# A change to a kernel

A Trainium2 kernel in raw Bass. Each change is traced through the code before it is run; then its result is given, and at the end why.

## The inputs

From the reference program:

~~~python
D_MODEL = 2048
BATCH = 1
SEQ = 256
DEPTH = 1
HEAD_DIM = 64
Q_CHUNK = 128
A_CONFIGS = ((128, 1), (512, 4), (2048, 16))
N_A_GROUPS = len(A_CONFIGS)
A_HEADS_PER_GROUP = 4
A_HEADS = N_A_GROUPS * A_HEADS_PER_GROUP
A_BLOCK = 128
B_HEADS = 8
MOBA_BLOCK = 256
MOBA_TOPK = 3
C_KV_HEADS = 3
C_GROUP = 4
C_HEADS = C_KV_HEADS * C_GROUP
CMP_STRIDE = 16
CMP_LEN = 2 * CMP_STRIDE
CMP_HIDDEN = 128
SLC_BLOCK = 64
SLC_TOPN = 16
WIN = 512
FORCE_SCORE = 1e9
N_HEADS = A_HEADS + B_HEADS + C_HEADS
MIX_WIDTH = N_HEADS * HEAD_DIM
A_WIDTH = 3 * A_HEADS * HEAD_DIM
B_WIDTH = 3 * B_HEADS * HEAD_DIM
C_Q_WIDTH = C_HEADS * HEAD_DIM
C_KV_WIDTH = 6 * C_KV_HEADS * HEAD_DIM
C_GATE_WIDTH = 3 * C_HEADS
IN_WIDTH = A_WIDTH + B_WIDTH + C_Q_WIDTH + C_KV_WIDTH + C_GATE_WIDTH
D_FF = 5632
CONV_WIDTH = 3
N_BUCKETS = 32
T5_MAX_DIST = 2048
EPS = 1e-6
NEG = -1e30
Q_SCALE = HEAD_DIM ** -0.5
PLE_DIM = 256
RMS_EPS = 1e-6
N_HEADS_2 = 16
QK_NOPE_DIM = 128
QK_ROPE_DIM = 64
Q_BLOCK = 128
def setup_inputs(seed=0):
    out = dict(first_inputs(seed))
    for name, value in second_inputs(seed + 1).items():
        if name != "x":
            out[name + "_2"] = value
    return out
def setup_inputs(seed=0):
    import zlib
    import numpy as np
    out = dict(_drawn_inputs(seed))
    spreads = {}
    factors = {'b_gate_2': 8.0,
     'q_norm_2': 4.885,
     'kv_norm_2': 3.661,
     'b_rg_a_2': 64.0,
     'b_rg_x_2': 63.598,
     'ple_norm_2': 25.015,
     'conv_b_2': 5.594,
     'ffn_norm_2': 2.708}
    for name, (base, spread) in spreads.items():
        noise = np.random.default_rng([zlib.crc32(name.encode()), seed]).standard_normal(out[name].shape)
        drawn = base * np.exp(spread * noise) if base else spread * noise
        out[name] = __import__('jax').numpy.asarray(drawn.astype(out[name].dtype))
    for name, factor in factors.items():
        out[name] = (out[name] * factor).astype(out[name].dtype)
    return out
~~~

## The kernel

This version passes the check below. Parts that the changes do not touch are left out, as marked.

~~~python
import concourse.bass as bass
from concourse import mybir
from contextlib import ExitStack
S = 256
NRAW = 5
NSPL = 4
COLS = 1024
UD = 1536
NEG = -1e30
LOW = -3.0e38
VEC = [("norm_attn", 16), ("norm_mlp", 16), ("norm_final", 16), ("attn_norm_2", 16), ("q_norm_2", 6),
       ("kv_norm_2", 4), ("ffn_norm_2", 16), ("ple_norm_2", 16), ("final_norm_2", 16), ("conv_w", 264),
# ... lines 13 to 23 left out
class Engine:
    def __init__(self, sem):
        self.sem, self.q, self.n, self.seen = sem, [], 0, {}
    def __call__(self, fn, waits=(), sig=True):
        self.q.append((self.fresh(waits), fn, (self.sem, 1) if sig else None))
        self.n += 1 if sig else 0
        return (self.sem, self.n) if sig else None
    def dma(self, fn, chan, waits=()):
        chan.n += 16
        self.q.append((self.fresh(waits), fn, (chan.sem, 16)))
        return (chan.sem, chan.n)
    def wait(self, waits):
        self.q.append((self.fresh(waits), None, None))
# ... lines 37 to 43 left out
    def last(self):
        return (self.sem, self.n) if self.n else None
    def play(self, eng):
        for waits, fn, inc in self.q:
            for sem, val in waits:
                eng.wait_ge(sem, val)
# ... lines 50 to 53 left out
class Chan:
    def __init__(self, sem):
        self.sem, self.n = sem, 0
class Buf:
    def __init__(self, ap, chan=None):
        self.ap, self.chan, self.free, self.busy = ap, chan, [], False
class Ring:
    def __init__(self, bufs):
        self.bufs, self.i = bufs, 0
    def next(self):
        b = self.bufs[self.i % len(self.bufs)]
        self.i += 1
        return b
def program(nc, D, out):
# ... lines 68 to 75 left out
    XT = tiled(keep("XT", 16 * S))
    HH, HL = tiled(keep("HH", 16 * S, f32r)), tiled(keep("HL", 16 * S, f32r))
# ... lines 78 to 83 left out
    def sem(name):
        if name not in sems:
            sems[name] = base.enter_context(nc.semaphore(name))
        return sems[name]
    def walk(plan, run):
        P, A, V, G, SP = (Engine(sem(f"s_{n}")) for n in ("pe", "act", "dve", "pool", "sp"))
        raw = Ring([Buf(raw_sb[:, i * COLS:(i + 1) * COLS], Chan(sem(f"s_w{i}"))) for i in range(NRAW)])
# ... lines 91 to 93 left out
        PP, PS, PT, PO = Ring(bank[0:2]), Ring(bank[2:4]), Ring(bank[4:6]), Ring(bank[6:8])
# ... lines 95 to 105 left out
        def allocator(stack):
            def alloc(cols, dt=fp32):
                names[0] += 1
                t = stack.enter_context(nc.sbuf_tensor(f"t{run}_{names[0]}", [128, cols], dt))
                return t[:, :]
            return alloc
        def tiles(ap):
            return ap.rearrange("p (k t) -> p k t", t=S)
# ... lines 114 to 118 left out
        def mm(o, l, r, start, stop, waits=(), sig=False):
            return P(lambda e: e.matmul(o, lhsT=l, rhs=r, start=start, stop=stop), waits, sig)
        def tr(o, i, waits=(), sig=False):
            idn = cc("ident")
            return P(lambda e: e.transpose(o, i, idn), waits, sig)
        def act(o, i, f, waits=(), **kw):
            return A(lambda e: e.activation(o, i, f, **kw), waits)
        def tt(o, a, b, op, waits=()):
            return V(lambda e: e.tensor_tensor(o, a, b, op), waits)
        def ts(o, a, s1, s2, op0, op1=None, waits=()):
            if op1 is None:
                return V(lambda e: e.tensor_scalar(o, a, s1, None, op0), waits)
            return V(lambda e: e.tensor_scalar(o, a, s1, s2, op0, op1), waits)
        def stt(o, a, s, b, op0, op1, waits=()):
            return V(lambda e: e.scalar_tensor_tensor(out=o, in0=a, scalar=s, in1=b, op0=op0, op1=op1), waits)
        def red(o, i, op, waits=(), **kw):
            return V(lambda e: e.tensor_reduce(o, i, AX, op, **kw), waits)
        def recip(o, i, waits=()):
            return V(lambda e: e.reciprocal(o, i), waits)
        def vcopy(o, i, waits=()):
            return V(lambda e: e.tensor_copy(o, i), waits)
        def vset(o, v, waits=()):
            return V(lambda e: e.memset(o, v), waits)
        flip = [0]
        def copy(o, i, waits):
            flip[0] ^= 1
            if flip[0]:
                return act(o, i, ACT.Copy, waits)
            return vcopy(o, i, waits)
        def halves(hi, lo, src, waits, pool=False):
            t = act(hi, src, ACT.Copy, waits)
            if pool:
                return G(lambda e: e.tensor_tensor(lo, src, hi.bitcast(fp32), ALU.subtract), [t])
            return tt(lo, src, hi.bitcast(fp32), ALU.subtract, [t])
# ... lines 153 to 185 left out
        def piece(src, cut=True, view=None, after=()):
            n = src.free_size()
            parts = src.shape[0]
            listed.append((src, view or (lambda ap: ap[0:parts, 0:n]), list(after), cut))
            if plan is None:
                return (spr.bufs[0] if cut else raw.bufs[0]), None
            if at["split"] <= at["use"]:
                pump()
            got = ready[at["use"]]
            at["use"] += 1
            return got
        def done(buf, tok):
            pump()
            buf.free, buf.busy = [tok], False
        THREE = ((0, 0), (0, 1), (1, 0))
        def go(gen):
            for _ in gen:
                pass
        def linT(srcs, rhs, rhs_toks, n, evac, ks=None):
            ps = PP.next()
            o = ps.ap[:, 0:S]
            kt = sum(s.free_size() // 128 for s in srcs)
            ks = ks or range(kt)
            k = 0
            for src in srcs:
                b, ld = piece(src)
                for j in range(src.free_size() // 128):
                    last = j == src.free_size() // 128 - 1
                    for a, c in THREE:
                        end = last and (a, c) == THREE[-1]
                        tok = mm(o, b.ap[a][:, j * 128:(j + 1) * 128], rhs[c][:, ks[k], :], k == 0 and a + c == 0,
                                 k == kt - 1 and (a, c) == THREE[-1],
                                 [ld, rhs_toks[ks[k]]] + (ps.free if k == 0 else []), end)
                    k += 1
                done(b, tok)
                if k == kt:
                    ps.free = evac(n, o, tok)
                yield
        def linN(srcs, lhs, lhs_toks, cols, evac, pool=()):
# ... lines 225 to 227 left out
            for n, src in enumerate(srcs):
                b, ld = piece(src, 2 if n in pool else True)
# ... lines 230 to 248 left out
        class Squares:
# ... lines 250 to 252 left out
            def add(self, tok):
# ... lines 254 to 259 left out
        def rmsnorm(src, gain, nkt, toks, NT, pair=None, dst=None, after=(), first=0, sums=None, then=None):
# ... lines 261 to 270 left out
            def second_half():
                k, o, b, th = wait.pop(0)
# ... lines 273 to 275 left out
            for k in range(nkt):
# ... lines 277 to 283 left out
                if pair is not None:
                    wait.append((k, o, b, act(pair[0][:, k, :], o, ACT.Copy, [out_t[k]] + list(after))))
# ... lines 286 to 289 left out
            while wait:
# ... lines 291 to 297 left out
        def softmax(job, SB, small):
            nk = (job["i"] + 1) * 128
            c = small.next()
            parts, scale = job["parts"], job.get("scale", 1.0)
# ... lines 302 to 312 left out
            if len(parts) == 1:
                t = ts(c.ap[:, 3:4], c.ap[:, 0:1], -scale, None, ALU.mult, waits=[t])
# ... lines 315 to 324 left out
            for u in parts:
# ... lines 326 to 328 left out
                else:
                    u["p"] = ts(o, o, c.ap[:, 7:8], None, ALU.mult, waits=[t2])
# ... lines 331 to 352 left out
        def weave(jobs, front, back, PB, fillers, lag=2):
            todo = [list(f) + [0, None][len(f) - 2:] for f in fillers]
# ... lines 355 to 383 left out
        ch_c, ch_v, ch_b, ch_t, *ch_x = (Chan(sem(f"s_{n}")) for n in ("c", "v", "b", "t", "x0", "x1", "x2", "x3"))
        xt = []
# ... lines 386 to 391 left out
        H = (HH, HL)
        st = ExitStack()
        al = allocator(st)
# ... lines 395 to 403 left out
        NT = Ring(PB.bufs + SB.bufs[0:2])
# ... lines 405 to 418 left out
        tpe = ots[:, 1536:1536 + 1440].rearrange("p (l k n) -> p l k n", l=32, k=3)
# ... lines 420 to 431 left out
        def make_bias(head, slot, after=()):
            src = bass.AP(D["toe"].tensor, head * 384, [[1, 128], [384, 4], [1, 256]])
            s, ld = piece(src, False, lambda ap: ap.rearrange("p (h t) -> p h t", h=4), [td])
# ... lines 435 to 446 left out
        def to_q(n, slot, after=()):
# ... lines 448 to 451 left out
        def to_k(w, n, slot, after=()):
# ... lines 453 to 456 left out
        def to_v(n, at, after=()):
# ... lines 458 to 474 left out
        def compress(br):
            ps = PP.next()
            for p in range(4):
                s, ld = piece(D["cw1"][br, p], False)
# ... lines 479 to 494 left out
            else:
                t0 = vset(hidR[:, :, :, :], 0.0)
                h3 = hid.rearrange("p (k n) -> p k n", k=3)
                for g in range(4):
                    t1 = vcopy(hidR[:, :, g, 0:15], h3, [t, t0])
# ... lines 500 to 532 left out
        def compressed(i):
# ... lines 534 to 552 left out
            t = ts(dn, dn, 1e-30, None, ALU.max, waits=[t])
# ... lines 554 to 569 left out
        def front(job):
            i, nk = job["i"], (job["i"] + 1) * 128
            parts = []
# ... lines 573 to 596 left out
                for n, tile in enumerate(job["tiles"]):
                    ot[tile] = copy(oT[:, tile, :], job["ps"][n].ap[:, 0:S], [tok])
                    job["ps"][n].free = [ot[tile]]
# ... lines 600 to 615 left out
        todo = []
# ... lines 617 to 634 left out
        todo = [(make_bias(12 + 4 * q, 4 * q, room), 1) for q in range(2)]
# ... lines 636 to 656 left out
        todo = [(linT([D["w_out"][n, :, 0:768], D["w_out"][n, :, 1280:2048]], H, os_, n, residual, early), 2)
# ... lines 658 to 666 left out
        st = ExitStack()
        al = allocator(st)
# ... lines 669 to 671 left out
        NT = Ring([Buf(al(S)) for _ in range(5)])
# ... lines 673 to 679 left out
        def up(n, ffb, k, ft):
            got = []
# ... lines 682 to 692 left out
        def down(c, ffb, ft, sums=None):
            m = len(ft)
            for n in range(16):
                go(linT([D["w_down"][n, :, c * COLS:c * COLS + m * 128]], ffb.ap, ft, n, residual))
                if sums and n:
                    sums.add(xt[n - 1])
            ffb.free = [P.last()]
        before = None
# ... lines 701 to 707 left out
        sums = Squares(XT, 16)
        down(*before, sums)
        again = Squares(XT, 16, NT)
        xt = rmsnorm(XT, "norm_final", 16, xt, NT, dst=XT, sums=sums, then=again)
        ends = fence()
        st.close()
        st = ExitStack()
        al = allocator(st)
        ots = al(16 * S)
        share(3, 1, 2)
        o2, Y = tiles(ots), tiles(al(16 * S))
        st2 = ExitStack()
        al = allocator(st2)
        LH, LL = tiles(al(10 * S, f32r)), tiles(al(10 * S, f32r))
        lat = o2
        HB = Ring([Buf([tiles(al(2 * S)), tiles(al(2 * S)), al(S),
                        al(512).rearrange("p (i c) -> p i c", i=2)]) for _ in range(3)])
        kp = al(S)
        SB = Ring([Buf(al(S)) for _ in range(4)])
        PB = Ring([Buf(al(S)) for _ in range(3)])
        small = smalls(al(64), 8)
        RW = Ring([Buf(al(S), Chan(sem(f"s_r{i}"))) for i in range(2)])
        for b in RW.bufs:
            b.free = ends
        RS = Ring([Buf([al(S) for _ in range(4)]) for i in range(2)])
        RO = Ring([Buf(al(S)) for _ in range(2)])
        NT = Ring([Buf(Y[:, i, :]) for i in range(10, 16)])
        sp = [al(16) for _ in range(4)]
        n4 = rmsnorm(XT, "attn_norm_2", 16, xt, NT, pair=H, sums=again)
# ... lines 737 to 742 left out
        for n in range(6):
            go(linT(two(D["w_cq"], n), H, n4, n, f_lat(0)))
        for n in range(4):
            go(linT(two(D["w_ckv"], n), H, n4, n, f_lat(6)))
        def rope(o, dst, waits):
            sw = RO.next()
            for b in (0, 64):
                for x, y in ((b, b + 32), (b + 32, b)):
                    t = act(sw.ap[x:x + 32, :], o[y:y + 32, :], ACT.Copy, waits + sw.free)
            t2 = tt(dst, o, cc("cos"), ALU.mult, [t, t_cst])
            t = tt(sw.ap, sw.ap, cc("sin"), ALU.mult, [t])
            t = tt(dst, dst, sw.ap, ALU.add, [t, t2])
# ... lines 755 to 757 left out
        def f_kr(_, o, tok):
            kpt.append(rope(o, kp, [tok]))
            return [kpt[0]]
        go(linT(two(D["w_kr"], 0), H, n4, 0, f_kr))
# ... lines 762 to 765 left out
        t1 = ts(sp[1], sp[0], 2.0, None, ALU.add, waits=[t])
        t1 = recip(sp[1], sp[1], [t1])
        t1 = tt(sp[1], sp[1], sp[0], ALU.mult, [t1])
        t2 = tt(sp[2], sp[1], sp[1], ALU.mult, [t1])
        t2 = ts(sp[3], sp[2], 1.0 / 19, 1.0 / 17, ALU.mult, ALU.add, [t2])
        for d in (15, 13, 11, 9, 7, 5, 3, 1):
            t2 = tt(sp[3], sp[3], sp[2], ALU.mult, [t2])
            t2 = ts(sp[3], sp[3], 1.0 / d, None, ALU.add, waits=[t2])
        t2 = tt(sp[3], sp[3], sp[1], ALU.mult, [t2])
        t2 = ts(sp[3], sp[3], 16.0, None, ALU.mult, waits=[t2])
        t2 = ts(sp[0], lam, -1.0, 0.0, ALU.mult, ALU.max, [t2])
        t2 = stt(sp[3], sp[0], 8.0, sp[3], ALU.mult, ALU.add, [t2])
        t_sp = ts(sp[2], sp[3], -1.0, None, ALU.mult, waits=[t2])
        for v in (sp[2], sp[3]):
            t_sp = ts(v, v, 0.5, None, ALU.mult, waits=[t_sp])
        for v, name in zip(sp[0:2], ("b_rg_a_2", "b_rg_x_2")):
            t_sp = ts(v, vcol(name, 0, 16), 0.5, None, ALU.mult, waits=[t_sp])
        yt = [None] * 16
        def recurrent(j):
# ... lines 785 to 787 left out
            t_rw = SP.dma(lambda e: e.dma_start(rw.ap, D["w_rg"][j]), rw.chan, rw.free)
            got = []
            def f_x(n, o, tok):
                t = act(xc, o, ACT.Identity, [tok, t_vec] + sr.free, bias=vcol("conv_b_2", n),
                        scale=vcol("conv_w_2", 48 + n))
                for k in (1, 2, 3):
                    t = stt(xc[:, k:S], o[:, 0:S - k], vcol("conv_w_2", 16 * (3 - k) + n), xc[:, k:S],
                            ALU.mult, ALU.add, [t])
                got.append(t)
                return [t]
            def f_y(n, o, tok):
                y = Y[:, n, :]
                t = act(y, o, ACT.Square, [tok] + nt_read)
                t = ts(y, y, 0.044715, 1.0, ALU.mult, ALU.add, [t])
                t = tt(y, y, o, ALU.mult, [t])
                t = act(y, y, ACT.Tanh, [t], scale=0.7978845608028654)
                got.append(stt(y, y, 1.0, o, ALU.add, ALU.mult, [t]))
                return [got[-1]]
            yield from linT(two(D["w_xr"], j), H, n4, j, f_x)
            yield from linT(two(D["w_yr"], j), H, n4, j, f_y)
            t_xc, t_y = got
            ps = PP.next()
            mm(ps.ap[:, 0:S], rw.ap[:, 0:128], xc, True, True, [t_rw, t_xc] + ps.free)
            tok = mm(ps.ap[:, S:2 * S], rw.ap[:, 128:256], xc, True, True, [], True)
# ... lines 812 to 815 left out
            t_g = stt(xc, w, 1.0, xc, ALU.add, ALU.mult, [t_i, tok])
            t_t = act(w, r, ACT.Tanh, [t_r, t_g], bias=sp[3][:, j:j + 1], scale=sp[3][:, j:j + 1])
            t_a = act(r, r, ACT.Exp, [t_t], bias=sp[2][:, j:j + 1], scale=sp[2][:, j:j + 1])
            t = ts(z, w, 1.0, None, ALU.add, waits=[t_t])
            t = recip(z, z, [t])
            t = stt(w, w, 0.5, z, ALU.mult, ALU.mult, [t])
            t = act(w, w, ACT.Sqrt, [t])
            t = vset(w[:, 0:1], 0.5, [t])
            t = tt(w, w, xc, ALU.mult, [t])
            t = V(lambda e: e.tensor_tensor_scan(z, r, w, 0.0, ALU.mult, ALU.add), [t, t_a])
            yt[j] = stt(Y[:, j, :], Y[:, j, :], 0.5, z, ALU.mult, ALU.mult, [t, t_y])
            sr.free = [yt[j]]
        nt_read = []
        go(recurrent(0))
        lq = rmsnorm(lat[:, 0:6, :], "q_norm_2", 6, lt[0:6], NT, pair=Lq)
        go(recurrent(1))
        lk = rmsnorm(lat[:, 6:10, :], "kv_norm_2", 4, lt[6:10], NT, pair=Lk)
        nt_read = [P.last(), V.last()]
        go(recurrent(2))
        to = [None] * 16
        heads = {}
        def project(p):
# ... lines 838 to 840 left out
            def put(dst):
                def f(_, o, tok):
                    d["t"].append(copy(dst, o, [tok] + hb.free))
                    return [d["t"][-1]]
                return f
            def f_qp(_, o, tok):
                d["t"].append(rope(o, qp, [tok] + hb.free))
                return [d["t"][-1]]
            def f_v(i, o, tok):
                d["t"].append(copy(mv[:, i, :], o, [tok] + hb.free))
                return [d["t"][-1]]
            for j in range(2):
                yield from linT([D["w_qn"][2 * p + j]], Lq, lq, 0, put(qn[:, j, :]))
            yield from linT([D["w_qp"][p]], Lq, lq, 0, f_qp)
            for j in range(2):
                yield from linT([D["w_kn"][2 * p + j]], Lk, lk, 0, put(kn[:, j, :]))
            yield from linN([D["w_v"][p]], Lk, lk, 256, f_v)
            heads[p] = d
        def mla_front(job):
# ... lines 860 to 863 left out
            job["parts"] = [{
# ... lines 865 to 870 left out
        def mla_back(job):
            h, ps = job["h"], job["ps"]
            job["parts"][0]["ofree"] = ps.free
# ... lines 874 to 878 left out
            if job["i"] == 1:
                job["done"] = finish
# ... lines 881 to 883 left out
        for h in range(16):
            ps = PO.next()
            for i in range(2):
                jobs.append({"h": h, "i": i, "ps": ps, "scale": 192.0 ** -0.5})
        go(project(0))
        go(recurrent(3))
        go(project(1))
        todo = []
        for p in range(6):
            todo += [(recurrent(4 + 2 * p), 4), (project(2 + p), 7, 4 * p + 3, 4 * p + 8), (recurrent(5 + 2 * p), 4)]
        weave(jobs, mla_front, mla_back, PB, todo)
        fence()
        st2.close()
        st2 = ExitStack()
        al = allocator(st2)
        OQ = tiles(al(16 * S, f32r)), tiles(al(16 * S, f32r))
        YQ = tiles(al(16 * S, f32r)), tiles(al(16 * S, f32r))
        GB = Ring([Buf(nrm[:, i * S:(i + 1) * S]) for i in range(2)])
        tos, tys, tm = [None] * 16, [None] * 16, [None] * 16
        M = o2
        def f_sig(g, col):
            def f(_, o, tok):
                g.free = [act(g.ap, o, ACT.Sigmoid, [tok, t_vec] + g.free, bias=vcol("b_gate_2", col))]
                return g.free
            return f
        for n in range(16):
            tos[n] = halves(OQ[0][:, n, :], OQ[1][:, n, :], o2[:, n, :], [to[n]])
        for n in range(16):
            g = GB.next()
            def f_o(m, o, tok):
                tm[m] = tt(M[:, m, :], o, g.ap, ALU.mult, [tok, tos[m]] + g.free)
                g.free = [tm[m]]
                return [tm[m]]
            go(linT(two(D["w_ga"], n), H, n4, n, f_sig(g, n)))
            go(linT(two(D["w_attn_o"], n), OQ, tos, n, f_o))
            tys[n] = halves(YQ[0][:, n, :], YQ[1][:, n, :], Y[:, n, :], [yt[n]])
        oq_read = [P.last()]
        tms = [None] * 16
        for n in range(16):
            g = GB.next()
            def f_y2(m, o, tok):
                t = tt(g.ap, o, g.ap, ALU.mult, [tok] + g.free)
                t1 = tt(M[:, m, :], M[:, m, :], g.ap, ALU.add, [t, tm[m]])
                g.free = [t1]
                tms[m] = halves(OQ[0][:, m, :], OQ[1][:, m, :], M[:, m, :], [t1] + oq_read)
                return [t]
            go(linT(two(D["w_gr"], n), H, n4, n, f_sig(g, 16 + n)))
            go(linT(two(D["w_rnn_o"], n), YQ, tys, n, f_y2))
        sums = Squares(XT, 16)
        for n in range(16):
            go(linT(two(D["w_out_2"], n), OQ, tms, n, residual))
            if n:
                sums.add(xt[n - 1])
# ... lines 937 to 943 stand in the diff
        UT = 2048 - UD
        xn = al(2 * UT).rearrange("p (i c) -> p i c", i=2)
        acc = al(2048)
        pqs = al(16 * S)
# ... lines 948 to 954 stand in the diff
        oh = [al(256).rearrange("p (a b) -> p a b", a=16) for _ in range(2)]
        tvl, tfl = (al(32).rearrange("p (c k) -> p c k", c=2) for _ in range(2))
        til = al(32).bitcast(u32).rearrange("p (c k) -> p c k", c=2)
        bv, bf, e1 = al(16), al(32), al(32)
        bc, bd = al(16).bitcast(u32), al(32).bitcast(u32)
        hsm = al(8)
        n5 = tiles(al(UT // 128 * S))
        big = [al(2048) for _ in range(3)]
        NT = Ring([Buf(pq[:, i, :]) for i in range(5)])
        t_n5 = rmsnorm(XT, "ffn_norm_2", 16, xt, NT, pair=H, dst=n5, first=UD // 128, sums=sums)
        ch_k = Chan(sem("s_k"))
        t_sk = SP.dma(lambda e: e.dma_start(sk, D["subkeys"]), ch_k, ends)
        tpq = [None] * 16
        pq_free = [P.last(), V.last()]
        def f_pq(n, o, tok):
            tpq[n] = act(pq[:, n, :], o, ACT.Copy, [tok] + pq_free)
            return [tpq[n]]
        def to_pq(n):
            return linT(two(D["w_peer_q"], n), H, t_n5, n, f_pq)
        stored = {}
        def dense(c):
            def f(i, o, tok):
                b = ST.next()
                t = act(b.ap, o, ACT.Copy, [tok] + b.free)
                dst = D["dense"][i * 128:(i + 1) * 128, 512 * c:512 * c + 512]
                b.free = [SP.dma(lambda e: e.dma_start(dst, b.ap), b.chan, [t])]
                stored[b] = b.free[0]
                return [t]
            return linN([D["u_dense"][c, :, j:j + COLS] for j in range(0, 4 * UD, COLS)], H, t_n5, 512, f, (1, 4))
        txn = [None, None]
        def natural(i):
            pt = PT.next()
            for k in range(UT // 128):
                tok = tr(pt.ap[:, k * 128:(k + 1) * 128], n5[:, k, i * 128:(i + 1) * 128],
                         [t_n5[UD // 128 + k]] + pt.free, k == UT // 128 - 1)
            txn[i] = act(xn[:, i, :], pt.ap[:, 0:UT], ACT.Copy, [tok])
            pt.free = [txn[i]]
        def top16(vals, idx, src, n, tok):
            b = s2.next()
            w = b.ap[:, 0:n]
            t = V(lambda e: e.max(vals[:, 0:8], src), [tok])
            V(lambda e: e.max_index(idx[:, 0:8], vals[:, 0:8], src), [t])
            t = V(lambda e: e.match_replace(w, vals[:, 0:8], src, LOW), [t] + b.free)
            yield 3 * n
            t = V(lambda e: e.max(vals[:, 8:16], w), [t])
            t = V(lambda e: e.max_index(idx[:, 8:16], vals[:, 8:16], w), [t])
            b.free = [t]
            yield 2 * n
            return t
        tga, tei, tep, scored, tpart, tco = {}, {}, {}, {}, {}, {}
        def score(i, h):
            ps = PS.next()
            for c in range(2):
                n = 2 * h + c
                tok = mm(ps.ap[:, c * 128:(c + 1) * 128], pq[:, n, i * 128:(i + 1) * 128],
                         sk[:, n * 128:(n + 1) * 128], True, True, [tpq[n], t_sk] + ps.free, c == 1)
            b = SC.next()
            t = act(b.ap, ps.ap[:, 0:256], ACT.Copy, [tok] + b.free)
            ps.free = [t]
            scored[i, h] = (b, t)
            return tok
        def select(i, h):
            b, t = scored[i, h]
            for c in range(2):
                t2 = yield from top16(tvl[:, c, :], til[:, c, :], b.ap[:, c * 128:(c + 1) * 128], 128, t)
            b.free = [t2]
            t = vcopy(tfl, til, [t2])
            t = tt(cand, tvl[:, 0, :].unsqueeze(2).to_broadcast([128, 16, 16]),
                   tvl[:, 1, :].unsqueeze(1).to_broadcast([128, 16, 16]), ALU.add, [t2])
            t2 = yield from top16(bv, bc, cand.rearrange("p a b -> p (a b)"), 256, t)
            for c, (op, k) in enumerate(((ALU.logical_shift_right, 4), (ALU.bitwise_and, 15))):
                t = ts(bd[:, 16 * c:16 * c + 16], bc, k, None, op, waits=[t2])
            t = vcopy(bf, bd, [t])
            for c in range(2):
                a = tt(oh[c], bf[:, 16 * c:16 * c + 16].unsqueeze(2).to_broadcast([128, 16, 16]),
                       cc("iota").unsqueeze(1).to_broadcast([128, 16, 16]), ALU.is_equal, [t, t_cst])
                a = tt(oh[c], oh[c], tfl[:, c, :].unsqueeze(1).to_broadcast([128, 16, 16]), ALU.mult, [a])
                a = red(e1[:, 16 * c:16 * c + 16], oh[c], ALU.add, [a])
                yield 768
            a = stt(e1[:, 0:16], e1[:, 0:16], 128.0, e1[:, 16:32], ALU.mult, ALU.add, [a])
            tei[i, h] = vcopy(eidx[:, i, 16 * h:16 * h + 16], e1[:, 0:16], [a])
            a = ts(e1[:, 16:32], e1[:, 0:16], cc("row")[:, i:i + 1], None, ALU.add, waits=[a])
            tep[i, h] = vcopy(epos[:, i, 16 * h:16 * h + 16], e1[:, 16:32], [a])
            g = gat[:, i, 16 * h:16 * h + 16]
            t = ts(g, bv, bv[:, 0:1], None, ALU.subtract, waits=[t2])
            t = act(g, g, ACT.Exp, [t], accum_out=hsm[:, 0:1])
            t = recip(hsm[:, 0:1], hsm[:, 0:1], [t])
            tga[i, h] = ts(g, g, hsm[:, 0:1], None, ALU.mult, waits=[t])
            yield 768
# ... lines 1044 to 1050 stand in the diff
                out=dst, out_offset=None, in_=D[table],
                in_offset=bass.IndirectOffsetOnAxis(ap=ix, axis=0)), chan, waits)
        def experts_in(n):
            for k in range(16):
                if 0 <= n < 16:
                    i, h = todo[n]
                    s, ld = got[n, k]
                    a, x, ac = s.ap, xn[:, i, :], actv[:, i, 16 * h + k:16 * h + k + 1]
                    tpart[i, h] = V(lambda e, a=a, x=x, ac=ac: e.tensor_tensor_reduce(
                        out=a, in0=a, in1=x, scale=1.0, scalar=0.0, op0=ALU.mult, op1=ALU.add, accum_out=ac),
                        [ld, txn[i]])
                    s.free = [tpart[i, h]]
                if 0 <= n + 1 < 16:
                    i, h = todo[n + 1]
# ... lines 1065 to 1113 stand in the diff
                i, h = todo[g // 16]
# ... lines 1115 to 1141 stand in the diff
                pt = PT.next()
                tok = tr(pt.ap[:, 0:128], acc[:, c * 128:(c + 1) * 128], [last["acc"]] + pt.free, True)
                x = XT[:, c, i * 128:(i + 1) * 128]
                xt[c] = tt(x, pt.ap[:, 0:128], x, ALU.add, [tok, xt[c]])
                pt.free = [xt[c]]
                if i and c:
                    sums.add(xt[c - 1])
            last["read"] = [tok]
            return sums
        for k in range(len(rows_v.bufs)):
            fetch(k)
# ... lines 1153 to 1160 stand in the diff
        st.close()
        st = ExitStack()
# ... lines 1163 to 1189 stand in the diff
        for c in range(4):
            t = SP.dma(lambda e, c=c: e.dma_start(
                out[512 * c:512 * c + 512, :].rearrange("(k p) t -> p k t", p=128), fin[:, 4 * c:4 * c + 4, :]),
# ... lines 1193 to 1198 stand in the diff
        _, (P, A, V, G, SP) = walk(listed, 1)
        block = base.enter_context(nc.Block())
        @block.sync
        def _(eng):
            SP.play(eng)
        @block.tensor
        def _(eng):
            P.play(eng)
        @block.scalar
        def _(eng):
            A.play(eng)
        @block.vector
        def _(eng):
            V.play(eng)
        @block.gpsimd
        def _(eng):
            G.play(eng)
def constants():
    import numpy as np
    import math
    f = np.float32
    p = np.arange(128)
    ident = np.eye(128, dtype=f)
    mask = np.where(np.arange(256)[None, :] <= 128 + p[:, None], 0.0, NEG).astype(f)
    half = 32
    inv = (1.0 / (np.float32(10000.0) ** (np.arange(half, dtype=f) / f(half)))).astype(f)
    ang = np.arange(256, dtype=f)[:, None] * inv[None, :]
    cos, sin = np.cos(ang).astype(f).T, np.sin(ang).astype(f).T
    cos4 = np.concatenate([cos] * 4, 0)
    sin4 = np.concatenate([-sin, sin, -sin, sin], 0)
    end = np.arange(15) * 16 + 31
    ok = np.stack([(end[None, :] <= (128 * i + p)[:, None]) for i in range(2)], 1).reshape(128, 30)
# ... lines 1231 to 1243 left out
    return np.ascontiguousarray(cst.astype(f)), np.ascontiguousarray(oneh.reshape(33, 4 * 384))
def layout(inp):
    import numpy as np
    g = {k: np.asarray(v) for k, v in inp.items()}
    def tiles(w, c=128):
        k, n = w.shape
        return np.ascontiguousarray(w.reshape(k // 128, 128, n // c, c).transpose(2, 1, 0, 3)).reshape(
            n // c, 128, (k // 128) * c)
    def cols(v):
        v = v.reshape(-1, v.shape[-1])
        return v.reshape(v.shape[0], -1, 128).transpose(2, 0, 1).reshape(128, -1)
    d = {}
    x = g["x"][0]
    d["xT"] = np.ascontiguousarray(x.T)
    d["pT"] = np.ascontiguousarray(g["p_2"][0, 0].T)
    d["vec"] = np.ascontiguousarray(np.concatenate([cols(g[n]) for n, _ in VEC], 1))
    d["cst"], d["oneh"] = constants()
    d["relT"] = np.ascontiguousarray(np.concatenate(
        [g["rel_table"].T, np.ones((1, 32), np.float32)], 0))
    d["peT"] = np.ascontiguousarray(g["cmp_pe"][0].transpose(2, 0, 1)).reshape(64, 64)
    d["cw2"] = np.ascontiguousarray(g["cmp_w2"][0].transpose(1, 0, 2)).reshape(128, 128)
    d["cw1"] = np.ascontiguousarray(
        g["cmp_w1"][0].reshape(2, 4, 8, 64, 128).transpose(0, 1, 3, 2, 4)).reshape(2, 4, 64, 1024)
    w = g["w_in"][0]
    d["w_in"] = tiles(w[:, :4608])
    kv = w[:, 4608:5760].reshape(2048, 6, 3, 64)
    d["w_cmp"] = tiles(kv[:, 0:2].reshape(2048, 384))
    d["w_kdup"] = tiles(np.stack([kv[:, 2:5:2]] * 2, 3).reshape(2048, 768))
    d["w_vcg"] = tiles(np.concatenate([kv[:, 3:6:2].reshape(2048, 384), w[:, 5760:]], 1), 420)
    d["w_v1"] = tiles(np.concatenate([w[:, 128 * c:128 * c + 256] for c in (4, 10, 16, 26, 28)], 1), 256)
    d["w_out"] = tiles(g["w_out"][0])
    d["w_up"] = tiles(g["w_up"][0])
    d["w_down"] = tiles(g["w_down"][0])
    w = g["w_in_2"][0]
    at = 0
    for name, n in (("w_cq", 768), ("w_ckv", 512), ("w_kr", 64), ("w_xr", 2048),
                       ("w_yr", 2048), ("w_ga", 2048), ("w_gr", 2048)):
        part = w[:, at:at + n]
        d[name] = tiles(np.concatenate([part, part], 1) if n == 64 else part, 128)
        at += n
    w = g["w_uq_2"][0].reshape(768, 16, 192)
    d["w_qn"] = tiles(np.ascontiguousarray(w[:, :, :128]).reshape(768, 2048))
    d["w_qp"] = tiles(np.ascontiguousarray(w[:, :, 128:]).reshape(768, 1024))
    w = g["w_ukv_2"][0].reshape(512, 16, 256)
    d["w_kn"] = tiles(np.ascontiguousarray(w[:, :, :128]).reshape(512, 2048))
    d["w_v"] = tiles(np.ascontiguousarray(w[:, :, 128:]).reshape(512, 2048), 256)
# ... lines 1290 to 1295 stand in the diff
    d["u_dense"] = np.ascontiguousarray(
        u[:, :UD].reshape(32, 512, UD // 128, 128).transpose(0, 3, 2, 1)).reshape(32, 128, 4 * UD)
    d["u_rest"] = np.ascontiguousarray(u[:, UD:])
    d["peer_v"] = g["peer_v_2"][0]
    return d
def kernel(**inputs):
    import numpy as np
    import concourse.bacc as bacc
    from concourse.bass_utils import run_bass_kernel_spmd as run
    nc = bacc.Bacc("TRN2", target_bir_lowering=False, num_devices=1)
    arrays = {f"in_{k}": np.ascontiguousarray(v) for k, v in layout(inputs).items()}
    D = {k[3:]: nc.dram_tensor(k, v.shape, mybir.dt.from_np(v.dtype), kind="ExternalInput").ap()
         for k, v in arrays.items()}
    D["dense"] = nc.dram_tensor("dense_scratch", (256, 16384), mybir.dt.float32).ap()
    D["dense_flat"] = D["dense"].rearrange("t (e o) -> (t e) o", o=1)
    D["toe"] = nc.dram_tensor("toe_scratch", (32, 384), mybir.dt.float32).ap()
    out = nc.dram_tensor("out_0", (2048, S), mybir.dt.float32, kind="ExternalOutput").ap()
    program(nc, D, out)
    r = run(nc, [arrays], core_ids=[0])
    return np.ascontiguousarray(r.results[0]["out_0"].T)[None]
~~~

## The check

Each version is built for the chip and then run in the instruction-level simulator with its race detector on. The run must end, and the outputs must be finite and agree with the reference within bounds. A version can fail by a data race, a semaphore race, a deadlock, NaN or inf, wrong values, a read of memory that it has not written, or a refusal by the build. The simulator fills memory that was never written with NaN and refuses most reads of bytes that still belong to an earlier tile. The race detector takes semaphore waits and drains, with what follows from them, as order. Queue order serves between TensorE's matmuls and transposes, except in the row-tile case below; on another engine it does not order a compute instruction's write after an earlier compute instruction's read, whatever the distance. It also counts as data races, when nothing orders them, two engines on one PSUM bank and 32-partition quadrant, reads included; two matmuls from different row tiles of one tiling mode into one bank and quadrant; and two Pool instructions in which different Q7 cores both read or both write the same 16 partitions, the cores being counted from each operand's start partition. A wait on an engine's compute instruction covers its earlier compute instructions. Most reads of SBUF or PSUM bytes last written under another tensor's name are refused, padding included.

## Change 1, to the kernel above

~~~diff
--- before.py
+++ after.py
@@ -937,7 +937,8 @@
         ends = fence()
         st2.close()
         st.close()
-        st = ExitStack()
+        outer, st = ExitStack(), ExitStack()
+        emb = tiles(allocator(outer)(16 * S))
         al = allocator(st)
         share(4, 1, 3)
         sk = al(2048)
@@ -948,7 +949,7 @@
         pq = tiles(pqs)
         eidx, epos = (al(256).bitcast(i32).rearrange("p (i k) -> p i k", i=2) for _ in range(2))
         gat, actv, elem = (al(256).rearrange("p (i k) -> p i k", i=2) for _ in range(3))
-        SC = Ring([Buf(al(256)) for _ in range(2)])
+        SC = Ring([Buf(al(256))])
         s2 = Ring([Buf(al(256)) for _ in range(2)])
         ST = Ring([Buf(al(512), Chan(sem(f"s_a{i}"))) for i in range(2)])
         cand = al(256).rearrange("p (a b) -> p a b", a=16)
@@ -1044,7 +1045,7 @@
         per = 2048 // UT
         rows_u = Ring([Buf(b[:, j * UT:(j + 1) * UT], Chan(sem(f"s_u{n}_{j}")))
                        for n, b in enumerate(big + [acc]) for j in range(per)])
-        ch_e = [Chan(sem(f"s_e{j}")) for j in range(2)]
+        ch_e = [Chan(sem(f"s_e{j}")) for j in range(6)]
         got = {}
         def gather(table, dst, chan, ix, waits):
             return G.dma(lambda e: e.indirect_dma_start(
@@ -1065,49 +1066,50 @@
                     s = rows_u.next()
                     got[n + 1, k] = s, gather("u_rest", s.ap, s.chan, eidx[:, i, 16 * h + k:16 * h + k + 1],
                                               [tei[i, h]] + s.free)
-                yield UT
+                yield UT if n >= 0 else 0
         def together(main, side):
-            side, spent, n = list(side), 0, 0
-            total = 16 * UT + 5 * 512 + 3 * 768
+            spent, n = 0, 0
+            total = 256 * UT + 16 * (5 * 512 + 3 * 768)
             pieces = sum(m[1] for m in main)
             for gen, _ in main:
                 for _ in gen:
                     n += 1
-                    while side and spent * pieces < total * n:
-                        step = next(side[0], None)
+                    while spent * pieces < total * n:
+                        step = next(side, None)
                         if step is None:
-                            side.pop(0)
-                        else:
-                            spent += step
-            for gen in side:
-                go(gen)
+                            break
+                        spent += step
+            go(side)
         go(to_pq(0))
         go(to_pq(1))
         for i in range(2):
             natural(i)
         todo = [(i, h) for i in range(2) for h in range(8)]
-        tok = None
-        for n in range(18):
-            main, side = [], []
-            if n:
-                side.append(experts_in(n - 2))
-            if n < 16:
-                tok = score(*todo[n])
-                side.append(select(*todo[n]))
-                main += [(to_pq(2 * n + j), 2) for j in (2, 3) if n < 7]
-            main += [(dense(c), UD // 256) for c in range(32 * n // 18, 32 * (n + 1) // 18)]
-            together(main, side)
+        read = []
+        def heads_in():
+            for n in range(18):
+                if n < 16:
+                    read[:] = [score(*todo[n])]
+                if n:
+                    yield from experts_in(n - 2)
+                if n < 16:
+                    yield from select(*todo[n])
+        main = []
+        for n in range(7):
+            main += [(to_pq(2 * n + 2), 2), (to_pq(2 * n + 3), 2), (dense(n), UD // 256)]
+        main += [(dense(n), UD // 256) for n in range(7, 32)]
+        together(main, heads_in())
         written = list(stored.values())
         rows_v = Ring([Buf(b, Chan(sem(f"s_v{j}"))) for j, b in enumerate(
             [pqs[:, 0:2048], pqs[:, 2048:4096]] + big)])
         for n, b in enumerate(rows_v.bufs):
-            b.free = [tok if n < 2 else tpart[1, 7]]
+            b.free = read if n < 2 else [tpart[1, 7]]
         last = {"acc": None, "read": [tpart[1, 7]]}
         def pick(n, k):
             i, h = todo[n]
-            k += 16 * h
-            got[i, h] = gather("dense_flat", elem[:, i, k:k + 1], ch_e[n % 2], epos[:, i, k:k + 1],
-                               [tep[i, h]] + written)
+            c = ch_e[2 + k // 4 if n == 0 else n % 2]
+            got[n, k // 4] = gather("dense_flat", elem[:, i, 16 * h + k:16 * h + k + 1], c,
+                                    epos[:, i, 16 * h + k:16 * h + k + 1], [tep[i, h]] + written)
         row = {}
         def fetch(g):
             if g < 256:
@@ -1115,27 +1117,56 @@
                 k = 16 * h + g % 16
                 s = rows_v.next()
                 row[g] = s, gather("peer_v", s.ap, s.chan, eidx[:, i, k:k + 1], [tei[i, h]] + s.free)
-        def coefficients(n):
+        def coefficients(n, parts):
             i, h = todo[n]
-            a = actv[:, i, 16 * h:16 * h + 16]
-            t = tt(a, a, elem[:, i, 16 * h:16 * h + 16], ALU.add, [got[i, h], tpart[i, h]])
-            t = act(a, a, ACT.Gelu_apprx_tanh, [t])
-            tco[i, h] = tt(a, a, gat[:, i, 16 * h:16 * h + 16], ALU.mult, [t, tga[i, h]])
+            w = 16 // parts
+            for c in range(parts):
+                a = actv[:, i, 16 * h + c * w:16 * h + c * w + w]
+                t = tt(a, a, elem[:, i, 16 * h + c * w:16 * h + c * w + w], ALU.add,
+                       [got[n, c if parts == 4 else 3], tpart[i, h]])
+                t = act(a, a, ACT.Gelu_apprx_tanh, [t])
+                t = tt(a, a, gat[:, i, 16 * h + c * w:16 * h + c * w + w], ALU.mult, [t, tga[i, h]])
+                for k in range(c * w, c * w + w):
+                    tco[n, k] = t
+                yield
         def experts_out(n):
             i, h = todo[n]
+            co = coefficients(n, 1 if n else 4)
             for k in range(16):
+                if k % 4 == 0:
+                    next(co, None)
                 s, ld = row[16 * n + k]
                 c = actv[:, i, 16 * h + k:16 * h + k + 1]
                 if h == 0 and k == 0:
-                    t = ts(acc, s.ap, c, None, ALU.mult, waits=[tco[i, h], ld] + last["read"])
+                    t = ts(acc, s.ap, c, None, ALU.mult, waits=[tco[n, k], ld] + last["read"])
                 else:
-                    t = stt(acc, s.ap, c, acc, ALU.mult, ALU.add, [tco[i, h], ld, last["acc"]])
+                    t = stt(acc, s.ap, c, acc, ALU.mult, ALU.add, [tco[n, k], ld, last["acc"]])
                 s.free = [t]
                 last["acc"] = t
                 fetch(16 * n + k + len(rows_v.bufs))
                 if n < 15 and k < 8:
                     pick(n + 1, 2 * k)
                     pick(n + 1, 2 * k + 1)
+        ch_p = Chan(sem("s_p"))
+        ppT = [o.rearrange("p a b -> p (a b)") for o in oh]
+        read_h = [P.last()]
+        tpe = [None] * 16
+        def embedding():
+            for k in range(2):
+                t_pp = SP.dma(lambda e, k=k: e.dma_start(ppT[k], D["pT"][128 * k:128 * k + 128]), ch_p, [tga[1, 7]])
+            tph = [halves(HH[:, k, :], HL[:, k, :], ppT[k], [t_pp] + read_h) for k in range(2)]
+            for c in range(4):
+                b, ld = piece(D["w_ple_proj"][c])
+                for j in range(4):
+                    ps = PP.next()
+                    for k in range(2):
+                        for x, y in THREE:
+                            w = b.ap[x][:, j * 256 + k * 128:j * 256 + k * 128 + 128]
+                            tok = mm(ps.ap[:, 0:S], w, H[y][:, k, :], k + x + y == 0, k == 1 and (x, y) == THREE[-1],
+                                     [ld, tph[k]] + ps.free, k == 1 and (x, y) == THREE[-1])
+                    tpe[4 * c + j] = act(emb[:, 4 * c + j, :], ps.ap[:, 0:S], ACT.Copy, [tok])
+                    ps.free = [tpe[4 * c + j]]
+                done(b, tok)
         def merge(i):
             sums = Squares(XT, 16) if i else None
             for c in range(16):
@@ -1153,8 +1184,9 @@
         for k in range(16):
             pick(0, k)
         for n in range(16):
-            coefficients(n)
             experts_out(n)
+            if n == 0:
+                embedding()
             if n % 8 == 7:
                 sums = merge(n // 8)
         fence()
@@ -1163,27 +1195,19 @@
         al = allocator(st)
         GB = Ring([Buf(al(S)) for _ in range(3)])
         NT = Ring([Buf(al(S)) for _ in range(6)])
-        ppT = tiles(al(2 * S))
-        pph = tiles(al(2 * S, f32r)), tiles(al(2 * S, f32r))
         fin = tiles(al(16 * S))
-        ch_p, ch_o = Chan(sem("s_p")), Chan(sem("s_out"))
-        t_pp = SP.dma(lambda e: e.dma_start(ppT, D["pT"].rearrange("(k p) t -> p k t", p=128)), ch_p,
-                      [e.last() for e in (P, A, V)])
+        ch_o = Chan(sem("s_out"))
         n6 = rmsnorm(XT, "ple_norm_2", 16, xt, NT, pair=H, sums=sums)
         sums = Squares(XT, 16)
-        tph = [halves(pph[0][:, k, :], pph[1][:, k, :], ppT[:, k, :], [t_pp]) for k in range(2)]
         for n in range(16):
             g = GB.next()
             def f_pg(m, o, tok):
-                g.free = [act(g.ap, o, ACT.Sigmoid, [tok] + g.free)]
-                return g.free
-            def f_pp(m, o, tok):
-                t = tt(g.ap, o, g.ap, ALU.mult, [tok] + g.free)
-                xt[m] = tt(XT[:, m, :], XT[:, m, :], g.ap, ALU.add, [t, xt[m]])
+                t = act(g.ap, o, ACT.Sigmoid, [tok] + g.free)
+                t1 = tt(g.ap, g.ap, emb[:, m, :], ALU.mult, [t, tpe[m]])
+                xt[m] = tt(XT[:, m, :], XT[:, m, :], g.ap, ALU.add, [t1, xt[m]])
                 g.free = [xt[m]]
                 return [t]
             go(linT(two(D["w_ple_gate"], n), H, n6, n, f_pg))
-            go(linT([D["w_ple_proj"][n]], pph, tph, n, f_pp))
             if n:
                 sums.add(xt[n - 1])
         t_f = rmsnorm(XT, "final_norm_2", 16, xt, NT, dst=fin, sums=sums)
@@ -1193,6 +1217,7 @@
                 ch_o, [t_f[4 * c + 3]])
         SP.wait([t])
         st.close()
+        outer.close()
         return listed, (P, A, V, G, SP)
     with base:
         listed, _ = walk(None, 0)
@@ -1290,6 +1315,8 @@
     d["w_rg"] = np.ascontiguousarray(np.concatenate([g["w_rg_a_2"][0], g["w_rg_x_2"][0]], 2))
     for name in ("w_attn_o", "w_rnn_o", "w_out", "w_peer_q", "w_ple_gate", "w_ple_proj"):
         d[name + ("_2" if name == "w_out" else "")] = tiles(g[name + "_2"][0])
+    d["w_ple_proj"] = np.ascontiguousarray(
+        d["w_ple_proj"].reshape(4, 4, 128, 256).transpose(0, 2, 1, 3)).reshape(4, 128, 1024)
     d["subkeys"] = np.ascontiguousarray(
         g["peer_subkeys_2"][0].reshape(16, 128, 128).transpose(2, 0, 1)).reshape(128, 2048)
     u = g["peer_u_2"][0]
~~~

### Trace

1. Hunks in order.
- Stacks: `outer` is added; `emb` (4096 columns) sits below `st`.
- `SC` goes from two buffers to one.
- `ch_e` goes from 2 to 6 channels.
- `experts_in` yields 0 for n = -1. `together` paces one long generator against one long main list. `heads_in` holds `score`, `experts_in` and `select`. `main` is 7 × (two `to_pq`, one `dense`), then 25 `dense`.
- `rows_v` free uses `read`; `got` is keyed by (n, k//4) for picks; `coefficients` becomes a generator, in four parts for n = 0.
- `embedding()` is new: `oh` reused as `ppT`, HH/HL columns 0 and 1 rewritten, PP banks, `emb` written, semaphore `s_p`.
- Last phase: `ppT`/`pph` removed, `f_pg` reads `emb`.
- `w_ple_proj` is packed as (4, 128, 1024).

2. Space. The phase holds emb 4096, sk 2048, xn 1024, acc 2048, pqs 4096, eidx/epos 512, gat/actv/elem 768, SC 256, s2 512, ST 1024, cand 256, oh 512, tvl/tfl/til 96, the small ones 136, n5 1024, big 6144. The sum is 24552 columns, 98208 bytes. The preceding passing phase holds ots 4096, Y 4096, OQ 8192, YQ 8192, which is 24576 columns, 98304 bytes, over the same persistent tensors. The new phase is 96 bytes smaller, so it fits unless padding takes more than that.

3. `SC` with one buffer. `score(n)` takes `b.free`, set by `select(n-1)`. In `heads_in`, `select(n-1)` has run to its end before `score(n)` is called, so the wait on the V token exists. No overlap here.

4. Does each `score(n)` come after the `to_pq` calls it needs? It waits on `tpq[n]` for 2h and 2h+1, read when `score` is called. Formerly `together` ended each round, with `to_pq(2n+2)` and `to_pq(2n+3)` finished, before the next `score`. That barrier is gone, and only the pacing remains.
- `pieces` = 7·(2+2+6) + 25·6 = 220.
- `total` = 256·512 + 16·(2560+2304) = 131072 + 77824 = 208896.
- Each main step therefore allows 208896/220 = 949.5 units of side work.
- One `select` costs 384+256+384+256+768+512 = 2560 and then 3·768 = 2304, together 4864.

5. First trips by hand.
- `score(0)` at step 1 needs `tpq[0]` and `tpq[1]`, both emitted by `go(to_pq(0))` and `go(to_pq(1))`.
- `select(0)` ends at spent 4864. `score(1)` follows when 4864 < 949.5·n, so at step 6. `to_pq(2)` fills steps 1–2 and `to_pq(3)` steps 3–4; linT calls `evac` before its last yield, so `tpq[2]` and `tpq[3]` are set.
- `experts_in(-1)` then yields sixteen zeros, and `select(1)` reaches 5248, 5504, 5888, 6144, 6912, 7424, 8192, 8960, 9728.
- At step 9 (limit 8545.7) spent reaches 8960. At step 10 (limit 9495.3) it reaches 9728.
- At step 11 the limit is 10444.8, and 9728 lies below it. `next(side)` enters n = 2 and calls `score(0, 2)`.

6. What has main emitted at step 11? Steps 1–4 are `to_pq(2)` and `to_pq(3)`, and steps 5–10 are `dense(0)` with one yield per source. Step 11 is the first half of `to_pq(4)`. `tpq[4]` is set at step 12 and `tpq[5]` at step 14. Both are still None.

7. Could the omitted body of `linN` change this? More than six yields per dense makes step 11 fall inside `dense(0)`, before `to_pq(4)` starts. `tpq[5]` would be ready only if `dense(0)` yielded at most three times, against the weight `UD // 256` = 6 and six sources. The finding survives the gap.

8. Does the None stop the build? `piece` returns `ld` as None in the dry walk and `linT` passes it as a wait, so `fresh` has to accept None. The matmul goes out with no wait on its `pq` operand.

9. What do the two matmuls read? The PE queue holds them before the matmuls that complete `to_pq(4)`, and all of `to_pq(5)`. By the Trainium skill's TensorE page, matmuls start and complete in program order, so the data cannot have been produced yet.
- c = 0 reads `pq[:, 4, 0:128]`. That is one of the five NT buffers of the ffn rmsnorm, so it can hold finite scratch.
- c = 1 reads `pq[:, 5, 0:128]`. NT covers only indices 0–4, and its first writer is `f_pq(5)`, later. `pqs` is a new tensor over memory held by ots, Y, OQ or YQ, or never used. The bytes were never written under its name.

10. Is it rather a race? `f_pq(4)` and `f_pq(5)` write on ACT after waiting on a later PE token, and a wait on an engine's compute instruction covers its earlier compute instructions. The premature read is thus ordered before the write. It is a certain read of unwritten data, not an unordered pair.

11. Later heads, briefly. `experts_in(0)` adds 16·512 = 8192, so n = 2 costs 13056 against 9495 per main block of ten steps. `score(3)` comes at spent 22784, step 24, exactly when `to_pq(7)` ends (steps 23–24 under six yields). From there main pulls ahead. Head 2 is the failing trip.

12. `embedding`. Both `ppT` loads add to `s_p`, and the `halves` wait for 32, which only both complete loads give. They overwrite `oh` after `tga[1, 7]`, past its last read on V. HH/HL writes wait on `read_h`, a PE token after all dense and query matmuls. Packing gives column j·256 + k·128, as the slices use. `start` is true only at k = x = y = 0. Each PP bank waits on its ACT evacuation.

13. Picks. Head 0 uses channels 2–5, four gathers each, and the part-c wait takes the fourth's full value. Later heads wait on `got[n, 3]`, the sixteenth gather on their channel, at a full count. `last["acc"]` still chains the sums.

14. Last phase. `emb` outlives `st` through `outer`, and `tpe[m]` orders its ACT write before the DVE read. `f_pg` multiplies two SBUF operands at partition 0 and returns the sigmoid token as the bank's free token, sufficient because only the sigmoid reads PSUM. Rebinding `tpe` would matter only if an omitted deferred lambda named the old view; that cannot be seen.

15. Forecast. The fault met first, on every schedule, is `score(0, 2)` issued at main step 11, three steps ahead of `tpq[5]`. Its second matmul reads `pq[:, 5, :]` before anything wrote it. The expected failure is a refused read of unwritten or foreign data.

Verdict before the run: it reads memory that it has not written, or goes out of bounds (chance of passing: 4 in 100).

### Result

The version read memory that it had not written, or went out of bounds.

~~~text
RuntimeError: Attempt to read data for sbuf tensor t1_91 (id: 234) accessed memory that's potentially conflicting with
  - t1_83 (line 109, 
~~~

## Trying a fix

Step 9 already found this fault. If `share` allocates nothing, counting from `pqs` as t1_91 makes t1_83 `OQ[0]`, whose bytes hold `pq[:, 5, :]`. The quoted message is cut. The repair must emit every query projection before its `score`; ordering `main` does so without changing the pacing.

~~~diff
--- before.py
+++ after.py
@@ -1095,8 +1095,6 @@
                 if n < 16:
                     yield from select(*todo[n])
-        main = []
-        for n in range(7):
-            main += [(to_pq(2 * n + 2), 2), (to_pq(2 * n + 3), 2), (dense(n), UD // 256)]
-        main += [(dense(n), UD // 256) for n in range(7, 32)]
+        main = [(to_pq(n), 2) for n in range(2, 16)]
+        main += [(dense(n), UD // 256) for n in range(32)]
         together(main, heads_in())
         written = list(stored.values())
~~~

The projections now fill main steps 1 to 28. `score(0, 2)` at step 11 needs `tpq[5]`, set at step 8; the next head comes at step 24 and needs `tpq[7]`, set at step 12; the head after that falls near step 38, past them all. The piece total stays 220 and no allocation changes. A race or wrong value in the later `embedding` or pick code may have been hidden, though the traced waits hold, so passing is likely. Chance of passing: 86 in 100.

The patched version passed the check.

The run confirms that the reordered `main` removes the refused read; the patched version was not run on a chip. The patch cures the fault. It gives up the alternation of query projections with dense blocks: `dense(0)` now begins at step 29. Only pacing still separates `score` from `tpq[n]`, so a guard in `heads_in` is another place to mend. That `share` allocates nothing was a guess at left-out lines.

## Why change 1 failed

The deciding rule is the check's: most reads of bytes last written under another tensor's name are refused, and this matmul's read was one of them. In the kernel before the change, each `together` call drained its `to_pq` pair before the next `score`, so both tokens existed when the matmuls were issued. A chip would be harmed: the Trainium skill's TensorE page says matmuls start and complete in program order, so stale columns would be scored.

The trace in hindsight. Steps 5 and 6 decided it: spent 9728 lies under 10444.8 at step 11, while `tpq[5]` comes at step 14. Step 2 recounts to 24552 columns against 24576, and the run got past the build, so the space doubt is settled. Step 7 rested on the omitted body of `linN`, but its bound of three yields recounts correctly. Step 8 inferred that `fresh` accepts None. Step 14 left the rebinding of `tpe` open; the patched version keeps it, as it keeps what steps 12 and 13 accepted, and passes.

To carry over. When per-round draining is replaced by cost-based pacing of two generators, compute the main step at which each consumer is issued and check that its producer's token has been set by then; a token still None gives no wait.
